# A change to a kernel

A Trainium2 kernel in raw Bass. Each change is traced through the code before it is run; then its result is given, and at the end why.

## The inputs

From the reference program:

~~~python
D_MODEL = 1024
BATCH = 1
SEQ = 256
DEPTH = 2
PLE_DIM = 256
D_MIX = D_MODEL
CONV_WIDTH = D_MIX // 4
CONV_GROUPS = 4
CONV_KERNEL = 31
SSD_WIDTH = D_MIX // 2
SSD_HEADDIM = 64
SSD_HEADS = SSD_WIDTH // SSD_HEADDIM
SSD_NGROUPS = 2
SSD_STATE = 128
SSD_CONV = 4
SSD_CHUNK = 128
MLA_HEADS = 4
MLA_NOPE_DIM = 64
MLA_ROPE_DIM = 32
MLA_V_DIM = D_MIX // 4 // MLA_HEADS
MLA_WIDTH = MLA_HEADS * MLA_V_DIM
MLA_Q_RANK = D_MODEL // 4
MLA_KV_RANK = D_MODEL // 8
ROPE_BASE = 10000.0
Q_BLOCK = 128
D_FF = 7 * D_MODEL // 2
N_EXPERTS = 8
TOP_K = 2
MOE_BLOCK = 128
N_DENSE = (DEPTH + 1) // 2
N_MOE = DEPTH // 2
CONV_IN = 2 * CONV_WIDTH
SSD_XBC = SSD_WIDTH + 2 * SSD_NGROUPS * SSD_STATE
IN_COLS = CONV_IN + SSD_WIDTH + SSD_XBC + SSD_HEADS + MLA_Q_RANK + MLA_KV_RANK + MLA_ROPE_DIM
RMS_EPS = 1e-6
LN_EPS = 1e-5
kernel_name = 'hybrid_conv_ssd_mla_moe_ple_trunk'
~~~

The reference program's inputs, by name, type and shape:

~~~text
x: float32 [1, 256, 1024]
p: float32 [2, 1, 256, 256]
positions: int32 [1, 256]
attn_norm_g: float32 [2, 1024]
w_in: float32 [2, 1024, 2472]
conv_dw_w: float32 [2, 31, 256]
conv_dw_b: float32 [2, 256]
conv_ln_g: float32 [2, 256]
conv_ln_b: float32 [2, 256]
ssd_conv_w: float32 [2, 4, 1024]
ssd_conv_b: float32 [2, 1024]
ssd_dt_bias: float32 [2, 8]
ssd_a_log: float32 [2, 8]
ssd_d: float32 [2, 8]
ssd_norm_g: float32 [2, 512]
mla_q_norm_g: float32 [2, 256]
mla_w_uq: float32 [2, 256, 384]
mla_kv_norm_g: float32 [2, 128]
mla_w_ukv: float32 [2, 128, 512]
w_out: float32 [2, 1024, 1024]
ffn_norm_g: float32 [2, 1024]
dense_w_gate: float32 [1, 1024, 3584]
dense_w_up: float32 [1, 1024, 3584]
dense_w_down: float32 [1, 3584, 1024]
moe_router: float32 [1, 1024, 8]
moe_w_gate: float32 [1, 8, 1024, 3584]
moe_w_up: float32 [1, 8, 1024, 3584]
moe_w_down: float32 [1, 8, 3584, 1024]
ple_norm_g: float32 [2, 1024]
ple_w_gate: float32 [2, 1024, 1024]
ple_w_proj: float32 [2, 256, 1024]
final_norm_g: float32 [1024]
~~~

## The kernel

This version passes the check below. Parts that the changes do not touch are left out, as marked.

~~~python
from contextlib import ExitStack
import numpy as np
import concourse.bass as bass
from concourse import mybir
F32 = mybir.dt.float32
F32R = mybir.dt.float32r
I32 = mybir.dt.int32
U32 = mybir.dt.uint32
ALU = mybir.AluOpType
ACT = mybir.ActivationFunctionType
AX = mybir.AxisListType
P = 128
D = 1024
KT = D // P
SEQ = 256
NT = SEQ // P
DEPTH = 2
PLE = 256
CONVW = 256
CK = 31
SSDW = 512
SH = 8
SHD = SSDW // SH
SG = 2
SN = 128
SCONV = 4
XBC = SSDW + 2 * SG * SN
XT = XBC // P
MH = 4
NOPE = 64
ROPE = 32
HR = ROPE // 2
VD = 64
QD = NOPE + ROPE
QRANK = 256
KVRANK = 128
FF = 3584
FB = 512
NCB = FF // FB
FKT = FF // P
NE = 8
RMS_EPS = 1e-6
LN_EPS = 1e-5
C_CONV, C_Z, C_XBC = 0, 2 * CONVW, 2 * CONVW + SSDW
C_SM = C_XBC + XBC
SMW = SH + QRANK + KVRANK + ROPE
S_CQ, S_CKV, S_KR = SH, SH + QRANK, SH + QRANK + KVRANK
B_SIZE = NT * SMW + 2 * NT * SSDW + 2 * NT * MH * QD + NT * MH * VD + 2 * MH * SEQ + 3 * SEQ
RAW_IN = (6, 7, 8, 9)
SLOTS = 7
UNIT = 2048
HIGHS = 6
LEAD, MOE_LEAD = 3, 4
HALF_K = KT // 2
OUT_ORDER = (3, 1, 2, 0)
EXPERT_UNITS = 6 * NCB
DOWN_UNITS = 2 * NCB
assert EXPERT_UNITS % SLOTS == 0 and EXPERT_UNITS % HIGHS == 0
NEG = -1e30
LIGHT = P // 2
CHUNK = 1024
NCH = -(-FF // CHUNK)
PAIRS = NE // 2
PAIR_UNITS = 2 * EXPERT_UNITS
GROUP = 4
GROUP_DOWN = GROUP // 2
GROUP_ALL = GROUP + GROUP_DOWN
GROUP_ENDS = tuple(8 * ch + 4 * u + 3 for ch in range(NCH - 1) for u in range(2)) + (25, 27, EXPERT_UNITS - 1)
DOWN0 = EXPERT_UNITS - DOWN_UNITS
def layout(parts):
    at, out = 0, {}
    for name, n in parts:
        out[name] = at
        at += n
    return out, at
CONST_PARTS = [("ident", P), ("tri", P), ("ones", P), ("group", P), ("iota", P), ("mask", 2 * P), ("inv", HR)]
LAYER_PARTS = [("g_attn", KT), ("g_ffn", KT), ("g_ple", KT), ("cw", 2 * CK), ("cb", 2), ("lng", 2), ("lnb", 2),
               ("sw", XT * SCONV), ("sb", XT), ("dtb", SH), ("alog", SH), ("dskip", SH), ("sng", SSDW // P),
               ("qg", 2), ("kvg", 1)]
CONST_AT, CONST_N = layout(CONST_PARTS)
LAYER_AT, LAYER_N = layout(LAYER_PARTS)
def trunk(nc, params, x, p, positions, w_in, w_uq, w_ukv, w_out, dense_g, dense_u, dense_d, router,
          moe_g, moe_u, moe_d, ple_g, ple_p, final_g, out):
    with ExitStack() as ctx:
        def sb(name, n, dt=F32):
            return ctx.enter_context(nc.sbuf_tensor(name, [P, n], dt))
        def sem(name):
            return ctx.enter_context(nc.semaphore(name))
        def shared(name, n, over, n_over):
            at = -(-nc.sbuf_base // 32) * 32
            buf = sb(name, n)
            return buf, nc.alloc_sbuf_tensor_at(over, [P, n_over], F32R, offset=at)
        w_hi = sb("w_hi", HIGHS * UNIT, F32R)
        ring, ring_lo = shared("ring", SLOTS * UNIT, "ring_lo", SLOTS * UNIT)
        h_b = sb("h", NT * D)
        xs_b = sb("xs", NT * D)
        xT_b, xT_r = shared("xT", 2 * NT * D, "xT_parts", 2 * NT * D)
        arena_a, arena_a_r = shared("arena_a", FKT * SEQ, "hidden_a", FKT * SEQ)
        arena_b, arena_b_r = shared("arena_b", B_SIZE, "hidden_b", B_SIZE)
        par = sb("par", CONST_N + DEPTH * LAYER_N)
        small, small_r = shared("small", 2 * MH * QD + MH * (NOPE + VD), "hidden_c", 2 * MH * QD + MH * (NOPE + VD))
        wq_b, wkv_b = small[:, 0:2 * MH * QD], small[:, 2 * MH * QD:]
        rt = sb("rt", KT * NE)
        pos_i = sb("pos_i", NT, I32)
        trig = sb("trig", 5 * NT * HR)
        tiny = sb("tiny", 418)
        counted_r = sb("counted", 8 * NE, F32R)
        tri_r = sb("tri_parts", P + 1, F32R)
        tinyi = sb("tinyi", 2 * 8, U32)
        route = sb("route", 6 * NE)
        order = sb("order", 1 + 4 * PAIRS, I32)
        psum = ctx.enter_context(nc.psum_tensor("psum", [P, 8, 512], F32))
        h = h_b[:, :].rearrange("p (t d) -> p t d", t=NT)
        xs = xs_b[:, :].rearrange("p (t d) -> p t d", t=NT)
        xT_hi = xT_r[:, 0:NT * D].rearrange("p (k s) -> p k s", k=KT)
        xT_lo = xT_r[:, NT * D:].rearrange("p (k s) -> p k s", k=KT)
        def const(name, n=P):
            return par[:, CONST_AT[name]:CONST_AT[name] + n]
        def lp(L, name, i=0, n=1):
            a = CONST_N + L * LAYER_N + LAYER_AT[name] + i
            return par[:, a:a + n]
        ident, tri, ones, group, iota = (const(n) for n in ("ident", "tri", "ones", "group", "iota"))
        mask = const("mask", 2 * P)
        class View:
            def __init__(self, buf, at, end):
                self.buf, self.at, self.end = buf, at, end
            def __call__(self, n):
                a, self.at = self.at, self.at + n
                assert self.at <= self.end, (self.at, self.end)
                return self.buf[:, a:a + n]
        va = View(arena_a, 0, FKT * SEQ)
        cpad = va(2 * (CK - 1 + SEQ)).rearrange("p (m s) -> p m s", m=2)
        xpad_f = va(XT * (SCONV - 1 + SEQ))
        xpad = xpad_f.rearrange("p (m s) -> p m s", m=XT)
        xbcT = va(XT * SEQ).rearrange("p (m s) -> p m s", m=XT)
        z = va(NT * SSDW).rearrange("p (t c) -> p t c", t=NT)
        cacc = va(2 * SEQ).rearrange("p (m s) -> p m s", m=2)
        csq = va(2 * SEQ).rearrange("p (m s) -> p m s", m=2)
        ctmp = va(4 * NT * HR)
        z_f = z.rearrange("p t c -> p (t c)")
        hT_hi = arena_a_r[:, :].rearrange("p (k s) -> p k s", k=FKT)
        hT_lo = arena_b_r[:, 0:FKT * SEQ].rearrange("p (k s) -> p k s", k=FKT)
        ehT_hi = arena_a_r[:, 0:FKT * P].rearrange("p (k s) -> p k s", k=FKT)
        ehT_lo = arena_a_r[:, FKT * P:].rearrange("p (k s) -> p k s", k=FKT)
        dec = xpad_f[:, 0:NT * SH * P].rearrange("p (t h l) -> p t h l", t=NT, h=SH)
        vb = View(arena_b, 0, B_SIZE)
        sm_f = vb(NT * SMW)
        sm = sm_f.rearrange("p (t c) -> p t c", t=NT)
        xd = vb(NT * SSDW).rearrange("p (t c) -> p t c", t=NT)
        dx = vb(NT * SSDW).rearrange("p (t c) -> p t c", t=NT)
        st = sm_f[:, 0:SSDW]
        qk_f = vb(2 * NT * MH * QD)
        qf = qk_f[:, 0:NT * MH * QD].rearrange("p (t h d) -> p t h d", t=NT, h=MH)
        kf = qk_f[:, NT * MH * QD:].rearrange("p (t h d) -> p t h d", t=NT, h=MH)
        sc = [s.rearrange("p (h k) -> p h k", h=MH) for s in (qk_f[:, 0:MH * P], qk_f[:, MH * P:3 * MH * P])]
        vs = vb(NT * MH * VD).rearrange("p (t h d) -> p t h d", t=NT, h=MH)
        qkT_f = vb(2 * MH * SEQ)
        qT = qkT_f[:, 0:MH * SEQ].rearrange("p (h s) -> p h s", h=MH)
        kT = qkT_f[:, MH * SEQ:].rearrange("p (h s) -> p h s", h=MH)
        prT_f = qkT_f[:, 0:3 * MH * P]
        cqT = vb(2 * SEQ).rearrange("p (k s) -> p k s", k=2)
        ckvT = vb(SEQ)
        cbm = cqT.rearrange("p k s -> p (k s)").rearrange("p (t g l) -> p t g l", t=NT, g=SG)
        btok = ckvT.rearrange("p (g n) -> p g n", g=SG)
        prT = [prT_f[:, 0:MH * P].rearrange("p (h b q) -> p h b q", h=MH, b=1),
               prT_f[:, MH * P:].rearrange("p (h b q) -> p h b q", h=MH, b=2)]
        YW = SSDW + MH * VD
        ytok = xs_b[:, 0:NT * YW].rearrange("p (t c) -> p t c", t=NT)
        xdd = xs_b[:, NT * YW:NT * YW + SSDW]
        yT_hi, yT_lo = xT_hi, xT_lo
        xT_halves = (z_f[:, 0:D], xs_b[:, 0:D])
        xT = [xT_halves[kt // HALF_K][:, kt % HALF_K * SEQ:kt % HALF_K * SEQ + SEQ] for kt in range(KT)]
        squares = [xs_b[:, i * 512:i * 512 + 512] for i in range(3)]
        router_squares = [dx[:, 0, :], dx[:, 1, :], xd[:, 0, :]]
        diag = xs_b[:, 3 * 512:3 * 512 + NT * P].rearrange("p (t s) -> p t s", t=NT)
# ... lines 176 to 194 left out
        def elT(kt):
            ch, n = kt // 8, 4 if kt < 24 else 2
            at = 8 * ch + kt % 8 % n * 2 + kt % 8 // n
            return elT_f[:, at * LIGHT:at * LIGHT + LIGHT]
# ... lines 199 to 206 left out
        parked = nc.dram_tensor("parked", (P, 2 * NT * 512), F32).ap()
# ... lines 208 to 235 left out
        STEPS = 2 * NE
# ... lines 237 to 278 left out
            def __init__(self):
                self.full = [sem(f"full{b}") for b in range(8)]
                self.free = [sem(f"free{b}") for b in range(8)]
                self.count = [0] * 8
                self.uses = {}
            def fill(self, pe, name, b):
                if self.count[b]:
                    pe.wait_ge(self.free[b], self.count[b])
                self.count[b] += 1
                self.uses[name] = (b, self.count[b])
                return psum[:, b, :]
            def is_full(self, name):
                return self.full[self.uses[name][0]]
            def filled(self, eng, name):
                b, n = self.uses[name]
                eng.wait_ge(self.full[b], n)
                return psum[:, b, :]
            def is_free(self, name):
                return self.free[self.uses[name][0]]
            def taken(self, name):
                b, n = self.uses[name]
                return self.free[b], n
# ... lines 301 to 309 left out
        MOE_USED = EXPERT_UNITS - len(GROUP_ENDS)
        HT_FILLS = FKT // 4
        SCATTER = (4, 7, 7, 7)
        LAST_SCATTER = (4, 7, 0, 1)
        LIGHT_G, LIGHT_U = (1, 0, 1, 0), (3, 2, 3, 2)
        def position(c):
            if c < DOWN0:
                return c // GROUP * GROUP_ALL + c % GROUP
            j = c - DOWN0
            return j // GROUP_DOWN * GROUP_ALL + GROUP + j % GROUP_DOWN
        def unit_at(half, p):
            n, r = divmod(p, GROUP_ALL)
            if r < GROUP:
                return half, n * GROUP + r
            return 1 - half, DOWN0 + n * GROUP_DOWN + r - GROUP
        ROUND = [[unit_at(half, p) for p in range(EXPERT_UNITS)] for half in range(2)]
        assert all(position(c) == p for half in range(2) for p, (k, c) in enumerate(ROUND[half]))
        def is_start(i, c):
            return isinstance(i, int) and i == 0 and c < DOWN0
        def ch_done(i, ch):
            return i * NCH + ch + 1
        def hT_done(i, n):
            return i * HT_FILLS + n + 1
        def sc_done(i, n):
            return i * 4 + n + 1
        def xg_done(i, half):
            return i * 2 + half + 1
        def d_done(i, half):
            return i * 2 + half + 1
        def light_bank(i):
            return 5 if isinstance(i, int) and i == 0 else 1
        def step_done(i, k):
            return i * 2 + k + 1
        def turn_of(i, c):
            return i * EXPERT_UNITS + S0 + c
        def ring_of(half, p):
            return N0 - DOWN_UNITS + half * EXPERT_UNITS + p
        def ring_heavy(c, start=False):
            return N0 + c if start else ring_of(0 if c < DOWN0 else 1, position(c))
        def ring_light(c):
            return ring_of(1 if c < DOWN0 else 0, position(c))
        def light_round(i, c):
            return i if c < DOWN0 else i + 1
        def by_cols(w, c0, n=SEQ):
            return [(w.rearrange("(k p) n -> p k n", p=P)[:, :, c0:c0 + n], KT, n)]
        def by_rows(w, c0, n=512):
            v = w.rearrange("(k p) n -> p k n", p=P)
            return [(v[:, i * HALF_K:(i + 1) * HALF_K, c0:c0 + n], HALF_K, n) for i in range(2)]
        def whole_rows(w, i):
            return [(w.rearrange("(k p) n -> p k n", p=P)[:, 2 * i:2 * i + 2, :], 2, D)]
        def layer_front(L):
            wi, wo = w_in[L], w_out[L]
            return (sum((by_cols(wi, C_CONV + SEQ * i) for i in range(2)), []) + by_rows(wi, C_SM, SMW)
                    + sum((by_cols(wi, C_XBC + SEQ * i) for i in range(4)), []) + by_rows(wi, C_Z)
                    + sum((whole_rows(wo, i) for i in OUT_ORDER), []))
        def layer_ple(L):
            return whole_rows(ple_p[L], 0) + by_rows(ple_g[L], 0) + by_rows(ple_g[L], 512)
        def expert_unit(g, u, d, c):
            if c >= DOWN0:
                return whole_rows(d, c - DOWN0)[0]
            if c >= 24:
                return by_rows(g if c < 26 else u, (NCH - 1) * CHUNK)[c % 2]
# ... lines 372 to 374 left out
        def swiglu_unit(g, u, d, c):
            if c < 4 * NCB:
                return by_rows(g if c % 4 < 2 else u, (c // 4) * FB)[c % 2]
            return whole_rows(d, c - 4 * NCB)[0]
        FRONT = layer_front(0)
        NF = len(FRONT)
# ... lines 381 to 387 left out
        EXACT = [g in RAW_IN or g - FRONT1 in RAW_IN for g in range(N0)]
        TURN = [g - sum(EXACT[:g]) for g in range(N0)]
        PARTED = [g for g in range(N0) if not EXACT[g]]
        S0 = len(PARTED)
        def turn(g):
            return S0 + g - N0 if g >= N0 else TURN[g]
        def raw(g, n=UNIT):
            return ring[:, (g % SLOTS) * UNIT:(g % SLOTS) * UNIT + n]
        def high(g, n=UNIT):
            a = turn(g) % HIGHS * UNIT
            return w_hi[:, a:a + n]
        def heavy_high(c):
            a = (S0 + c) % HIGHS * UNIT
            return w_hi[:, a:a + UNIT]
        def low(g, n=UNIT):
            return ring_lo[:, (g % SLOTS) * UNIT:(g % SLOTS) * UNIT + n]
        def landed(g, i=0):
            return i * (16 * PAIR_UNITS // SLOTS) + 16 * (g // SLOTS + 1)
# ... lines 406 to 408 left out
        def _(pe):
# ... lines 410 to 427 left out
            def product(o, a, b, first, final):
                mm(o, a[0], b[0], start=first, stop=False)
                mm(o, a[0], b[1], start=False, stop=False)
                return mm(o, a[1], b[0], start=False, stop=final)
            def at(parts, *index):
                return tuple(x[index] for x in parts)
            ALLP = slice(None)
# ... lines 435 to 449 left out
            def wait_xT(kt):
                if kt // 2 in xT_banks:
                    pe.wait_ge(*xT_banks.pop(kt // 2))
# ... lines 453 to 491 left out
            def tokens_by_channels(keys, bs, n, between=None):
                for i in range(2):
                    half_product(keys, bs, n, i, None if i else between)
            def transpose_half(L, half):
                transpose_x(("n", 3 * L + 1), lambda t, half: banks.taken(("o", L, t, half)), 2, (2 * half, 2 * half + 1))
# ... lines 497 to 735 left out
            def embedding(L, w, half, t, b):
                o = banks.fill(pe, ("pp", L, half, t), b)
                for k in range(2):
                    last = product(o, at((pT_hi[L], pT_lo[L]), ALLP, k, slice(t * P, t * P + P)),
                                   at(w, ALLP, k, slice(half * 512, half * 512 + 512)), k == 0, k == 1)
                last.then_inc(banks.is_full(("pp", L, half, t)), 1)
# ... lines 742 to 857 left out
            def heavy_down(i, j):
                c = DOWN0 + j
                pe.wait_ge(lo_ready, turn_of(i, c) + 1)
                w = tuple(b.rearrange("p (k n) -> p k n", k=2) for b in (heavy_high(c), low(ring_heavy(c))))
# ... lines 862 to 873 left out
            def halves_of(b, x, w, n, first, final):
                for half in range(2):
                    last = mm(psum[half * LIGHT:half * LIGHT + LIGHT, b, 0:n], x, w[:, half * n:half * n + n],
                              start=first, stop=final)
                return last
# ... lines 879 to 896 left out
            def light_down(i, j, tail=False):
                g = ring_light(DOWN0 + j) if not tail else N0 - DOWN_UNITS + j
                pe.wait_ge(loaded[g % SLOTS], landed(g, i + 1))
                if j == 0 and tail:
# ... lines 901 to 934 left out
            def heavy_up(i):
                behind = not (isinstance(i, int) and i == 0)
                for k, c in ROUND[0]:
                    if k:
                        if behind:
                            light_down(i - 1, c - DOWN0)
                        continue
                    heavy_in(i, c)
# ... lines 943 to 951 left out
            def light_up(i, last=False):
                behind = not (isinstance(i, int) and i == 0)
                for k, c in ROUND[1]:
                    if k:
                        light_in(i, c)
                        if c in (25, 26) and not last:
                            if c == 25:
                                pe.wait_ge(lg_free, ch_done(i, 2))
                            else:
                                pe.wait_ge(lu_free, ch_done(i, 2))
                            for kt in range(4):
                                gather(i + 1, 0, kt + 4 * (c - 25))
                        continue
                    j = c - DOWN0
                    heavy_down(i, j)
                    if j == 0:
                        heavy_hidden(i, 6)
                    elif j == 1 and behind:
                        spread_gates(i - 1, 1)
                    elif j in (3, 7, 11, 13):
                        light_hidden(i, (3, 7, 11, 13).index(j))
                    elif j in (5, 9) and behind:
                        scatter_two(i - 1, 2 + (j - 5) // 4)
                    if j == 11:
                        spread_gates(i, 0)
# ... lines 977 to 1009 left out
            def after_unit(c, k):
                pe.wait_ge(lo_ready, turn_of(n_iter, c) + 1)
                return tuple(b.rearrange("p (k n) -> p k n", k=k) for b in (high(N0 + c), low(N0 + c)))
            def last_x(half):
                transpose_x(("n", 3 * DEPTH - 1), lambda t, half: (sc_free, sc_done(n_iter - 1, 2 * half + t)), 4,
                            (2 * half, 2 * half + 1))
# ... lines 1016 to 1037 left out
        def count_used(c):
            return sum(1 for n in range(c + 1) if n not in GROUP_ENDS)
# ... lines 1040 to 1053 left out
        def reader_at(r, half, p):
            first = isinstance(r, int) and r == 0
            if p < 0 and half:
                return heavy_reader(0, DOWN0 + p) if first else reader_at(r, 0, p + EXPERT_UNITS)
            if p < 0:
                return last_reader[N0 + p] if first else reader_at(r - 1, 1, p + EXPERT_UNITS)
# ... lines 1060 to 1065 left out
        def tail_back(n_iter, j, back):
            if j >= back:
                return light_reader(n_iter - 1, DOWN0 + j - back)
            return reader_at(n_iter, 0, j - back)
        def high_reader(i, c):
            if c >= HIGHS:
                return heavy_reader(i, c - HIGHS)
            if isinstance(i, int) and i == 0:
                return last_reader[PARTED[S0 + c - HIGHS]]
            return heavy_reader(i - 1, EXPERT_UNITS + c - HIGHS)
        @block.sync
        def _(sp):
            def load(g, src, k, n):
                sp.dma_start(raw(g, k * n).rearrange("p (k n) -> p k n", k=k), src).then_inc(loaded[g % SLOTS], 16)
# ... lines 1080 to 1087 left out
            def expert(at):
                which = order[0:1, at:at + 1] if isinstance(at, int) else order[0:1, bass.ds(at, 1)]
                ex = sp.value_load(which, min_val=0, max_val=NE - 1)
                return tuple(w[0, bass.ds(ex, 1)].rearrange("a k n -> (a k) n") for w in (moe_g, moe_u, moe_d))
            def beside(i, half, up, down):
                for p, (k, c) in enumerate(ROUND[half]):
                    sp.wait_ge(*reader_at(i, half, p - SLOTS))
                    load(ring_of(half, p), *expert_unit(*(up if c < DOWN0 else down), c))
            def pair(i):
                heavy, light_before = expert(i * 2 + 1), expert(i * 2)
                beside(i, 0, heavy, light_before)
                beside(i, 1, expert(i * 2 + 2), heavy)
            first = expert(1)
            for c in range(DOWN0):
                sp.wait_ge(*reader_at(0, 0, c - SLOTS))
                load(N0 + c, *expert_unit(*first, c))
# ... lines 1104 to 1112 left out
            for j in range(DOWN_UNITS):
                sp.wait_ge(*tail_back(n_iter, j, SLOTS))
                load(N0 - DOWN_UNITS + j, *expert_unit(*last, DOWN0 + j))
            for c, u in enumerate(after_moe):
                sp.wait_ge(*tail_back(n_iter, DOWN_UNITS + c, SLOTS))
# ... lines 1118 to 1153 left out
        def _(act):
            A = nc.scalar.activation
            def split(g):
                act.wait_ge(loaded[g % SLOTS], landed(g))
                if turn(g) >= HIGHS:
                    act.wait_ge(*last_reader[PARTED[turn(g) - HIGHS]])
                A(high(g, sizes[g]), raw(g, sizes[g]), ACT.Copy).then_inc(hi_ready, 1)
            def moe_split(i, c, g, landing):
                act.wait_ge(loaded[g % SLOTS], landing)
                act.wait_ge(*high_reader(i, c))
                A(heavy_high(c), raw(g), ACT.Copy).then_inc(hi_ready, 1)
            warmings = [0]
            def warm_up():
                warmings[0] += 1
                A(warm, const("ones", 1), ACT.Sqrt).then_inc(table_in, 1)
            def warmed():
                act.wait_ge(table_in, warmings[0])
# ... lines 1171 to 1177 left out
            def norm(k, quarters, squared=0):
                if k:
                    warm_up()
                for i in range(squared, 4):
                    square(k, i, quarters)
                roots(k, quarters)
# ... lines 1184 to 1199 left out
            def take_pT(L):
                o = banks.filled(act, ("pT", L))
                A(pT_hi[L], o.rearrange("p (k s) -> p k s", k=2), ACT.Copy).then_inc(p_hi_ready, 1)
            def park(half, t):
                o = banks.filled(act, ("pp", 1, half, t))
                a = (2 * half + t) * 512
                A(parking[:, a:a + 512], o, ACT.Copy).then_inc(banks.is_free(("pp", 1, half, t)), 1)
# ... lines 1207 to 1249 left out
                def silu_xbc(m0, m1):
                    for m in range(m0, m1):
                        if m % 2 == 0:
                            act.wait_ge(xtap_ready, 4 * L + m // 2 + 1)
                        A(xbcT[:, m, :], xbcT[:, m, :], ACT.Silu, bias=lp(L, "sb", m)).then_inc(xbc_ready, 1)
# ... lines 1255 to 1339 left out
            for L in range(DEPTH):
# ... lines 1341 to 1363 left out
                        last.then_inc(banks.is_free((("n", 3 * L + 1), 2 * half)), 1)
                if L == 0:
                    split(f + 2)
                else:
                    park(0, 0)
                roots(3 * L + 1, o_added)
                if L == 0:
                    act.wait_ge(rstd_ready, 1)
                    h_done = [(t, half, banks.taken(("d", t, half))) for t, half in quarters]
                    for c in range(EXPERT_UNITS):
                        cb = c // 4
                        if c < 4 * NCB and c % 4 == 1:
                            for t in range(NT):
                                o = banks.filled(act, ("g", cb, t))
                                if cb:
                                    act.wait_ge(*banks.taken(("u", cb - 1, t)))
                                A(dsg[:, t, :], o, ACT.Silu, scale=rstd[:, t:t + 1]).then_inc(banks.is_free(("g", cb, t)), 1)
                        if c < EXPERT_UNITS - 1:
                            split(f + c + LEAD)
                        if (4 < c < 4 * NCB and c % 4 == 1) or c == 4 * NCB:
                            for t in range(NT):
                                o = banks.filled(act, ("hT", cb - 1, t))
                                A(hT_hi[:, 4 * cb - 4:4 * cb, t * P:t * P + P],
                                  o.rearrange("p (k s) -> p k s", k=4), ACT.Copy).then_inc(h_hi_ready, 1)
                else:
                    act.wait_ge(rstd_ready, 2 * L + 1)
                    act.wait_ge(dv_ready, 1)
                    for t in range(NT):
                        last = A(ev[:, t:t + 1], dv[:, t:t + 1], ACT.Exp, scale=rstd[:, t:t + 1])
                    last.then_inc(ev_ready, 1)
                    park(0, 1)
                    park(1, 0)
                    park(1, 1)
                    act.wait_ge(flag_ready, 2)
                    before_last = act.value_load(order[0:1, 0:1], min_val=PAIRS - 2, max_val=2 * PAIRS - 2)
                    last_pair, n_iter = before_last + 1, before_last + 2
                    def take_heavy(i, half):
                        act.wait_ge(xg_full, xg_done(i, half))
                        A(xg_hi[:, 4 * half:4 * half + 4, :],
                          psum[:, (1, 3)[half], :].rearrange("p (k s) -> p k s", k=4), ACT.Copy).then_inc(moe_x_hi, 1)
                    def take_light(i):
                        act.wait_ge(lxg_full, i + 1)
                        A(xl_f, psum[:, light_bank(i), :], ACT.Copy).then_inc(lx_ready, 1)
                    def silu(i, ch):
                        act.wait_ge(g_full, ch_done(i, ch))
                        if ch:
                            act.wait_ge(u_free, ch_done(i, ch - 1))
                        n = CHUNK if ch < NCH - 1 else 512
                        A(sg_f[:, 0:n], psum[:, 0:n // 512, :].rearrange("p b c -> p (b c)"), ACT.Silu).then_inc(
                            g_free, 1)
                    def light_silu(i, ch):
                        act.wait_ge(lg_full, ch_done(i, ch))
                        if ch:
                            act.wait_ge(lu_free, ch_done(i, ch - 1))
                        n = 512 if ch < NCH - 1 else 256
                        A(light_s[:, 0:n], psum[:, LIGHT_G[ch], 0:n], ACT.Silu).then_inc(lg_free, 1)
                    def light_hi(i, ch):
                        act.wait_ge(lT_full, ch_done(i, ch))
                        n = 512 if ch < NCH - 1 else 256
                        A(elT_f[:, ch * 512:ch * 512 + n], psum[:, 4, 0:n], ACT.Copy).then_inc(lT_ready, 1)
                    def take_gates(i, k, b=7):
                        act.wait_ge(selgT_full, step_done(i, k))
                        A(selgT_f[k], psum[:, b, 0:NT * P], ACT.Copy).then_inc(selgT_ready, 1)
                    def heavy_hi(i, r):
                        act.wait_ge(hT_full, hT_done(i, r))
                        A(ehT_hi[:, 4 * r:4 * r + 4, :], psum[:, (4, 7)[r % 2], :].rearrange("p (k s) -> p k s", k=4),
                          ACT.Copy).then_inc(heavy_h_hi, 1)
                    def take_heavy_y(i):
                        for half in range(2):
                            act.wait_ge(d_full, d_done(i, half))
                            A(heavy_y[:, half * 512:half * 512 + 512], psum[:, 5 + half, :], ACT.Copy).then_inc(
                                ysb_ready, 1)
                    def take_light_y(i, b=5):
                        act.wait_ge(ld_full, i + 1)
                        A(light_y, psum[:, b, :], ACT.Copy).then_inc(ly_ready, 1)
                    take_heavy(0, 0)
                    act.wait_ge(loaded[N0 % SLOTS], landed(N0))
                    act.wait_ge(*last_reader[PARTED[turn(N0) - HIGHS]])
                    A(high(N0)[:, 0:CHUNK], raw(N0)[:, 0:CHUNK], ACT.Copy).then_inc(first_hi, 1)
                    A(high(N0)[:, CHUNK:], raw(N0)[:, CHUNK:], ACT.Copy).then_inc(hi_ready, 1)
                    split(N0 + 1)
                    take_heavy(0, 1)
                    take_light(0)
                    split(N0 + 2)
                    split(N0 + 3)
                    def split_at(i, half, p):
                        if p >= EXPERT_UNITS:
                            i, half, p = (i, 1, p - EXPERT_UNITS) if half == 0 else (i + 1, 0, p - EXPERT_UNITS)
                        k, c = ROUND[half][p]
                        if k == 0:
                            g = ring_of(half, p)
                            moe_split(i, c, g, landed(g, i))
                    def heavy_up(i):
                        start = isinstance(i, int) and i == 0
                        for p, (k, c) in enumerate(ROUND[0]):
                            if p == 0 and not start:
                                take_heavy_y(i - 1)
                                light_hi(i - 1, NCH - 1)
                            if k == 0:
                                if c == 26 and not start:
                                    take_light(i)
                                if c in (10, 18, 26):
                                    heavy_hi(i, 2 * (c // 8) - 2)
                                elif c in (11, 19, 27):
                                    heavy_hi(i, 2 * (c // 8) - 1)
                                if c in (3, 11, 19, 25):
                                    silu(i, c // 8)
                                if start and c + MOE_LEAD < DOWN0:
                                    g = ring_heavy(c + MOE_LEAD, True)
                                    moe_split(i, c + MOE_LEAD, g, landed(g))
                            if not start:
                                split_at(i, 0, p + MOE_LEAD)
                    def light_up(i, last=False):
                        behind = not (isinstance(i, int) and i == 0)
                        for p, (k, c) in enumerate(ROUND[1]):
                            before = ROUND[1][p - 1] if p else None
                            if p == 0 and behind:
                                take_light_y(i - 1)
                            if before == (0, DOWN0):
                                heavy_hi(i, 6)
                            elif before == (0, DOWN0 + 1) and behind:
                                take_gates(i - 1, 1)
                            elif before in ((0, DOWN0 + 3), (0, DOWN0 + 7), (0, DOWN0 + 11)):
                                light_hi(i, (before[1] - DOWN0) // 4)
                                if before[1] == DOWN0 + 11:
                                    take_gates(i, 0)
                            elif before in ((1, 3), (1, 11), (1, 19), (1, 25)):
                                light_silu(i, before[1] // 8)
                            if (k, c) == (1, 26) and not last:
                                take_heavy(i + 1, 0)
                            elif (k, c) == (1, 27) and not last:
                                take_heavy(i + 1, 1)
                            if not last or p + MOE_LEAD < EXPERT_UNITS:
                                split_at(i, 1, p + MOE_LEAD)
                    def last_downs(i):
                        take_heavy_y(i)
                        light_hi(i, NCH - 1)
                        for j in range(DOWN_UNITS):
                            if j == 9:
                                take_gates(i, 1, 5)
                            if j == DOWN_UNITS - MOE_LEAD:
                                after_split(i + 1, 0)
                        take_light_y(i, 2)
                    def after_split(n, c):
                        moe_split(n, c, N0 + c, landed(N0 + c, n))
                    heavy_up(0)
                    for i in range(PAIRS - 2):
                        light_up(i)
                        heavy_up(i + 1)
                    with act.Fori(PAIRS - 3, before_last) as before:
                        light_up(before + 1)
                        heavy_up(before + 2)
                    light_up(last_pair, last=True)
                    last_downs(last_pair)
                    h_done = [(t, half, (sc_free, sc_done(n_iter - 1, 2 * half + t))) for half in range(2) for t in range(NT)]
                if L:
                    for half in range(2):
                        after_split(n_iter, 1 + half)
                        take_xT(3 * L + 2, L, "g_ple", (2 * half, 2 * half + 1))
                else:
                    take_pT(L)
                    take_xT(3 * L + 2, L, "g_ple")
                    split(f + EXPERT_UNITS + 2)
                warm_up()
                for i in range(4):
                    square(3 * L + 2, i, h_done)
                roots(3 * L + 2, h_done)
                act.wait_ge(rstd_ready, 2 * L + 2)
                h_added = [(t, half, (h_ready, 4 * L + 2 * half + t + 1)) for half in range(2) for t in range(NT)]
                def first_half_squares():
                    for i in range(2):
                        square(3 * L + 3, i, h_added)
                def gates(half):
                    for t in range(NT):
                        if L == DEPTH - 1 and half and t:
                            square(3 * DEPTH, 2, h_added)
                        o = banks.filled(act, ("pg", L, half, t))
                        buf = sg if half == 0 else hs
                        A(buf[:, t, :], o, ACT.Sigmoid, scale=rstd[:, t:t + 1]).then_inc(banks.is_free(("pg", L, half, t)), 1)
                f = NF + EXPERT_UNITS
                if L == 0:
                    split(f + 3)
                    gates(0)
                    split(f + 4)
                    first_half_squares()
                    split(FRONT1)
                    gates(1)
                else:
                    after_split(n_iter, 3)
                    gates(0)
                    first_half_squares()
                    gates(1)
            norm(3 * DEPTH, h_added, squared=3)
        @block.vector
        def _(dve):
            V = nc.vector
            steps = [0]
            def step(ins):
                steps[0] += 1
                ins.then_inc(dve_step, 1)
                dve.wait_ge(dve_step, steps[0])
            def means_of(k, by_half=False):
                for t in range(NT):
                    i = t if by_half else 2 * t
                    dve.wait_ge(sumsq, 4 * k + i + 1)
                    V.tensor_scalar(ms[:, t:t + 1], ss[:, 2 * t:2 * t + 1], 1.0 / D, RMS_EPS, ALU.mult,
                                    ALU.add).then_inc(ms_ready, 1)
            def rstd_of(k):
                dve.wait_ge(rms_ready, NT * (k + 1))
                if k % 3:
                    V.reciprocal(rstd, rms).then_inc(rstd_ready, 1)
                    dve.wait_ge(rstd_ready, k - k // 3)
                else:
                    step(V.reciprocal(rstd, rms))
            def diagonals():
                for t in range(NT):
                    V.tensor_scalar(diag[:, t, :], ident, rstd[:, t:t + 1], None, ALU.mult).then_inc(xs_ready, 1)
            def f32(v):
                return v.bitcast(F32)
            def split(g):
                dve.wait_ge(hi_ready, turn(g) + 1)
                V.tensor_tensor(low(g, sizes[g]), raw(g, sizes[g]), f32(high(g, sizes[g])),
                                ALU.subtract).then_inc(lo_ready, 1)
            def moe_split(i, c, g):
                dve.wait_ge(hi_ready, turn_of(i, c) + 1)
                V.tensor_tensor(low(g), raw(g), f32(heavy_high(c)), ALU.subtract).then_inc(lo_ready, 1)
            def rest(lo, exact, hi, gain=None):
                if gain is None:
                    return V.tensor_tensor(lo, exact, f32(hi), ALU.subtract)
                return V.scalar_tensor_tensor(out=lo, in0=exact, scalar=gain, in1=f32(hi), op0=ALU.mult,
                                              op1=ALU.subtract)
# ... lines 1595 to 1602 left out
            def join_xT(L):
                dve.wait_ge(*banks.taken((("n", 3 * L), 3)))
                for half, o in enumerate(xT_halves):
                    kts = slice(half * HALF_K, half * HALF_K + HALF_K)
                    V.tensor_tensor(o.rearrange("p (k s) -> p k s", k=HALF_K), f32(xT_hi[:, kts, :]), f32(xT_lo[:, kts, :]),
                                    ALU.add).then_inc(exact_ready, 1)
            def bc(v, n):
                return v.unsqueeze(len(v.shape)).to_broadcast(list(v.shape) + [n])
            def heads(v, n=SH):
                return v.rearrange("p (h d) -> p h d", h=n)
# ... lines 1613 to 1883 left out
            def take_pT(L):
                dve.wait_ge(p_hi_ready, L + 1)
                o = banks.filled(dve, ("pT", L))
                rest(pT_lo[L], o.rearrange("p (k s) -> p k s", k=2), pT_hi[L]).then_inc(banks.is_free(("pT", L)), 1)
            def experts():
# ... lines 1889 to 1902 left out
                def pairs(v):
                    return v.rearrange("p (t e) -> p t e", t=NT)
                def each(v):
                    return v.unsqueeze(2).to_broadcast([P, NT, NE])
# ... lines 1907 to 1919 left out
                def across(v, n):
                    return v.unsqueeze(1).to_broadcast([P, n, NE])
                def sort(v0, n):
                    rows = slice(v0, v0 + n)
                    step(V.tensor_tensor(picked[:, rows], where.unsqueeze(1).to_broadcast([P, n, NE, NE]),
                                         table[:, rows].unsqueeze(2).to_broadcast([P, n, NE, NE]), ALU.mult))
                    step(V.tensor_reduce(ranked[:, rows], picked[:, rows], AX.X, ALU.add))
# ... lines 1927 to 1943 left out
                def by_step(t, b, buf):
                    return buf[:, t, b * NE:b * NE + NE].rearrange("p (i k) -> p i k", k=2)
# ... lines 1946 to 1949 left out
                def column(buf, t, i, k):
                    return buf[:, t, 2 * i + k:2 * i + k + 1] if isinstance(i, int) else buf[:, t, bass.ds(i * 2 + k, 1)]
                def build_sel(i, k):
                    n = LIGHT if k else P
                    for t in range(NT):
                        last = V.tensor_scalar(sel[:, t, 0:n], iota[:, 0:n], column(slot_of, t, i, k),
                                               rstd[:, t:t + 1], ALU.is_equal, ALU.mult)
                    last.then_inc(sel_ready, 1)
                def build_selg(i, k):
                    if k or not (isinstance(i, int) and i == 0):
                        dve.wait_ge(selgT_full, step_done(i, k) - 1)
                    for t in range(NT):
                        at, gate = column(slot_of, t, i, k), column(gate_of, t, i, k)
                        if k:
                            last = V.tensor_scalar(selg[:, t, :].rearrange("p (r s) -> p r s", r=2),
                                                   iota[:, 0:LIGHT].unsqueeze(1).to_broadcast([P, 2, LIGHT]),
                                                   at, gate, ALU.is_equal, ALU.mult)
                        else:
                            last = V.tensor_scalar(selg[:, t, :], iota, at, gate, ALU.is_equal, ALU.mult)
                    last.then_inc(selg_ready, 1)
                def take_heavy(i, half):
                    dve.wait_ge(moe_x_hi, xg_done(i, half))
                    kts = slice(4 * half, 4 * half + 4)
                    rest(xg_lo[:, kts, :], psum[:, (1, 3)[half], :].rearrange("p (k s) -> p k s", k=4),
                         xg_hi[:, kts, :]).then_inc(xg_free, 1)
                def gated(i, ch):
                    dve.wait_ge(g_free, ch_done(i, ch))
                    dve.wait_ge(u_full, ch_done(i, ch))
                    n = CHUNK if ch < NCH - 1 else 512
                    V.tensor_tensor(hs_f[:, 0:n], psum[:, 2:2 + n // 512, :].rearrange("p b c -> p (b c)"),
                                    sg_f[:, 0:n], ALU.mult).then_inc(u_free, 1)
                def light_gated(i, ch):
                    dve.wait_ge(lg_free, ch_done(i, ch))
                    dve.wait_ge(lu_full, ch_done(i, ch))
                    if ch:
                        dve.wait_ge(lT_full, ch_done(i, ch - 1))
                    n = 512 if ch < NCH - 1 else 256
                    V.tensor_tensor(light_h[:, 0:n], psum[:, LIGHT_U[ch], 0:n], light_s[:, 0:n], ALU.mult).then_inc(
                        lu_free, 1)
                def heavy_rest(i, r):
                    dve.wait_ge(heavy_h_hi, hT_done(i, r))
                    rest(ehT_lo[:, 4 * r:4 * r + 4, :], psum[:, (4, 7)[r % 2], :].rearrange("p (k s) -> p k s", k=4),
                         ehT_hi[:, 4 * r:4 * r + 4, :]).then_inc(hT_free, 1)
                def add_back(i, n, banks_of=SCATTER, nth=None):
                    t, half = divmod(n, 2)
                    dve.wait_ge(sc_full, sc_done(i, n if nth is None else nth))
                    v = h[:, t, half * 512:half * 512 + 512]
                    V.tensor_tensor(v, v, psum[:, banks_of[n], :], ALU.add).then_inc(sc_free, 1)
                build_sel(0, 0)
                sort(3, 1)
                step(V.scalar_tensor_tensor(out=mx, in0=ranked[:, 3, 0:1], scalar=float(LIGHT - P),
                                            in1=ranked[:, 3, PAIRS:PAIRS + 1], op0=ALU.add, op1=ALU.max))
                step(V.tensor_scalar(mx, mx, LIGHT + 0.5, float(PAIRS), ALU.is_gt, ALU.mult))
                V.tensor_scalar(order[:, 0:1], mx, float(PAIRS - 2), None, ALU.add).then_inc(flag_ready, 1)
                dve.wait_ge(ev_ready, 1)
                step(V.tensor_scalar(g1, ev, 1.0, None, ALU.add))
                step(V.reciprocal(g1, g1))
                step(V.tensor_tensor(g2, ev, g1, ALU.mult))
                V.tensor_tensor(pairs(o1), pairs(o1), each(g1), ALU.mult)
                step(V.tensor_tensor(pairs(o2), pairs(o2), each(g2), ALU.mult))
                step(V.tensor_tensor(table[:, 4:6, :], pairs(o1), pairs(o2), ALU.add))
                sort(4, 2)
                for t in range(NT):
                    rank = ranked[:, t, :].rearrange("p (k i) -> p i k", k=2)
                    for k in range(2):
                        V.tensor_scalar(by_step(t, 1, slot_of)[:, :, k], rank[:, :, k],
                                        -1.0 - (LIGHT if k else P), None, ALU.add)
                    gate = ranked[:, 2 * NT + t, :].rearrange("p (k i) -> p i k", k=2)
                    for b in range(2):
                        V.tensor_copy(by_step(t, b, gate_of), gate)
                dve.wait_ge(flag_ready, 2)
                before_last = dve.value_load(order[0:1, 0:1], min_val=PAIRS - 2, max_val=2 * PAIRS - 2)
                last_pair, n_iter = before_last + 1, before_last + 2
                take_heavy(0, 0)
                dve.wait_ge(xg_full, xg_done(0, 1))
                build_sel(0, 1)
                dve.wait_ge(first_hi, 1)
                V.tensor_tensor(low(N0)[:, 0:CHUNK], raw(N0)[:, 0:CHUNK], f32(high(N0)[:, 0:CHUNK]),
                                ALU.subtract).then_inc(first_lo, 1)
                dve.wait_ge(hi_ready, S0 + 1)
                V.tensor_tensor(low(N0)[:, CHUNK:], raw(N0)[:, CHUNK:], f32(high(N0)[:, CHUNK:]),
                                ALU.subtract).then_inc(lo_ready, 1)
                split(N0 + 1)
                take_heavy(0, 1)
                split(N0 + 2)
                split(N0 + 3)
                def split_at(i, half, p):
                    if p >= EXPERT_UNITS:
                        i, half, p = (i, 1, p - EXPERT_UNITS) if half == 0 else (i + 1, 0, p - EXPERT_UNITS)
                    k, c = ROUND[half][p]
                    if k == 0:
                        moe_split(i, c, ring_of(half, p))
                def heavy_up(i):
                    start = isinstance(i, int) and i == 0
                    for p, (k, c) in enumerate(ROUND[0]):
                        if k == 0:
                            if c == 8 and not start:
                                build_selg(i - 1, 1)
                            if c == 5 and not start:
                                build_sel(i, 1)
                            elif c in (7, 15, 23):
                                gated(i, c // 8)
                            elif c in (11, 19, 27):
                                if start and c == 19:
                                    dve.wait_ge(parked_out, 16)
                                heavy_rest(i, 2 * (c // 8) - 2)
                            elif c in (12, 20):
                                heavy_rest(i, 2 * (c // 8) - 1)
                            if c == 27:
                                gated(i, NCH - 1)
                            if not start and c in (14, 15):
                                add_back(i - 1, c - 14)
                            if start and c + MOE_LEAD < DOWN0:
                                moe_split(i, c + MOE_LEAD, ring_heavy(c + MOE_LEAD, True))
                            if c == 27:
                                heavy_rest(i, 5)
                        if not start:
                            split_at(i, 0, p + MOE_LEAD)
                def light_up(i, last=False):
                    behind = not (isinstance(i, int) and i == 0)
                    for p, (k, c) in enumerate(ROUND[1]):
                        before = ROUND[1][p - 1] if p else None
                        if before == (0, DOWN0):
                            heavy_rest(i, 6)
                        elif before == (0, DOWN0 + 5) and behind:
                            add_back(i - 1, 2)
                        elif before == (0, DOWN0 + 9) and behind:
                            add_back(i - 1, 3)
                        elif before in ((1, 7), (1, 15), (1, 23), (1, 27)):
                            light_gated(i, before[1] // 8)
                        if (k, c) == (1, 9):
                            build_selg(i, 0)
                        elif (k, c) == (1, 13) and not last:
                            build_sel(i + 1, 0)
                        elif (k, c) == (1, 27) and not last:
                            take_heavy(i + 1, 0)
                        elif (k, c) == (0, DOWN0 + DOWN_UNITS - 1) and not last:
                            take_heavy(i + 1, 1)
                        if not last or p + MOE_LEAD < EXPERT_UNITS:
                            split_at(i, 1, p + MOE_LEAD)
                def after_split(n, c):
                    moe_split(n, c, N0 + c)
                def last_downs(i):
                    build_selg(i, 1)
                    after_split(i + 1, 0)
                heavy_up(0)
                for i in range(PAIRS - 2):
                    light_up(i)
                    heavy_up(i + 1)
                with dve.Fori(PAIRS - 3, before_last) as before:
                    light_up(before + 1)
                    heavy_up(before + 2)
                light_up(last_pair, last=True)
                last_downs(last_pair)
                for nth, n in enumerate((0, 2, 1, 3)):
                    add_back(n_iter - 1, n, LAST_SCATTER, nth)
                return n_iter
            V.memset(eps_rms, RMS_EPS)
            V.memset(eps_ln, LN_EPS).then_inc(eps_ready, 1)
            n_iter = None
            for L in range(DEPTH):
                f = NF + L * FRONT1
                means_of(3 * L, L > 0)
                rstd_of(3 * L)
                if L == 0:
                    dve.wait_ge(params_in, 16)
                diagonals()
                split(f - NF)
                take_xT(3 * L, L, "g_attn")
                for g in range(1, 4):
                    split(f - NF + g)
                join_xT(L)
                mixers(L)
                take_columns(L, 1)
                if L == 0:
                    split(f + 2)
                means_of(3 * L + 1, by_half=True)
                rstd_of(3 * L + 1)
                if L == 0:
                    for c in range(EXPERT_UNITS):
                        cb = c // 4
                        if c < EXPERT_UNITS - 1:
                            split(f + c + LEAD)
                        if c < 4 * NCB and c % 4 == 3:
                            for t in range(NT):
                                dve.wait_ge(*banks.taken(("g", cb, t)))
                                o = banks.filled(dve, ("u", cb, t))
                                V.scalar_tensor_tensor(out=dhs[:, t, :], in0=o, scalar=rstd[:, t:t + 1],
                                                       in1=dsg[:, t, :], op0=ALU.mult, op1=ALU.mult).then_inc(
                                                           banks.is_free(("u", cb, t)), 1)
                        if (4 < c < 4 * NCB and c % 4 == 1) or c == 4 * NCB:
                            for t in range(NT):
                                dve.wait_ge(h_hi_ready, NT * (cb - 1) + t + 1)
                                o = banks.filled(dve, ("hT", cb - 1, t))
                                w = (slice(None), slice(4 * cb - 4, 4 * cb), slice(t * P, t * P + P))
                                rest(hT_lo[w], o.rearrange("p (k s) -> p k s", k=4), hT_hi[w]).then_inc(
                                    banks.is_free(("hT", cb - 1, t)), 1)
                    for t in range(NT):
                        for half in range(2):
                            o = banks.filled(dve, ("d", t, half))
                            v = h[:, t, half * 512:half * 512 + 512]
                            V.tensor_tensor(v, v, o, ALU.add).then_inc(banks.is_free(("d", t, half)), 1)
                else:
                    n_iter = experts()
                if L == 0:
                    take_pT(L)
                if L == 0:
                    take_xT(3 * L + 2, L, "g_ple")
                    split(f + EXPERT_UNITS + 2)
                else:
                    for half in range(2):
                        take_xT(3 * L + 2, L, "g_ple", (2 * half, 2 * half + 1))
                        moe_split(n_iter, 1 + half, N0 + 1 + half)
                means_of(3 * L + 2, by_half=L > 0)
                rstd_of(3 * L + 2)
                embed(L, n_iter)
            k = 3 * DEPTH
            means_of(k, by_half=True)
            rstd_of(k)
            dve.wait_ge(gfin_in, 16)
            for t in range(NT):
                for c in (slice(0, 512), slice(512, D)):
                    V.scalar_tensor_tensor(out=xs[:, t, c], in0=h[:, t, c], scalar=rstd[:, t:t + 1], in1=gfin[:, c],
                                           op0=ALU.mult, op1=ALU.mult).then_inc(out_ready, 1)
def _constants():
# ... lines 2175 to 2179 left out
    parts = [np.eye(P), i[:, None] <= i[None, :], np.ones((P, P)), group, np.tile(i, (P, 1)), mask,
             np.tile(inv, (P, 1))]
    return [a.astype(np.float32) for a in parts]
def _by_partition(a):
    a = np.asarray(a)
    return np.moveaxis(a.reshape(a.shape[:-1] + (-1, P)), -1, 0)
def _spread(a):
    return np.broadcast_to(np.asarray(a)[None], (P,) + np.asarray(a).shape)
def kernel(**inputs):
# ... lines 2189 to 2209 left out
    args = [nc.dram_tensor("in_" + n, a.shape, mybir.dt.from_np(a.dtype), kind="ExternalInput").ap()
            for n, a in arrays.items()]
    out = nc.dram_tensor("out", (1, SEQ, D), F32, kind="ExternalOutput").ap()
# ... lines 2213 to 2216 left out
~~~

## The check

Each version is built for the chip and then run in the instruction-level simulator with its race detector on. The run must end, and the outputs must be finite and agree with the reference within bounds. A version can fail by a data race, a semaphore race, a deadlock, NaN or inf, wrong values, a read of memory that it has not written, or a refusal by the build. The simulator fills memory that was never written with NaN and refuses most reads of bytes that still belong to an earlier tile.

## Change 1, to the kernel above

~~~diff
--- before.py
+++ after.py
@@ -62,7 +62,7 @@
 NCH = -(-FF // CHUNK)
 PAIRS = NE // 2
 PAIR_UNITS = 2 * EXPERT_UNITS
-GROUP = 4
+GROUP = 2
 GROUP_DOWN = GROUP // 2
 GROUP_ALL = GROUP + GROUP_DOWN
 GROUP_ENDS = tuple(8 * ch + 4 * u + 3 for ch in range(NCH - 1) for u in range(2)) + (25, 27, EXPERT_UNITS - 1)
~~~

### Trace

1. One hunk: `GROUP = 4` becomes `GROUP = 2`. By derivation `GROUP_DOWN` goes from 2 to 1 and `GROUP_ALL` from 6 to 3. This touches `position`, `unit_at`, `ROUND`, `ring_heavy`, `ring_light`, and the order in which SP, PE, ACT and DVE walk the MoE units. Affected resources are the ring slots, `w_hi`, `hi_ready`, `lo_ready` and every hook keyed on a neighbour in `ROUND`.

2. Build arithmetic: EXPERT_UNITS = 42, DOWN_UNITS = 14, DOWN0 = 28. `position(27)` = 13*3+1 = 40, and for j = 13 it is 13*3+2 = 41. `unit_at(half, 2)` gives (1-half, 28) and `unit_at(half, 41)` gives (1-half, 41). The map is a bijection on 0..41, so the printed assert holds. 42 is still divisible by SLOTS = 7 and HIGHS = 6.

3. Order: six positions used to hold U U U U D D and now hold U U D U U D. Odd down units keep their places (j = 1 at 5, j = 3 at 11, j = 11 at 35). Even ones move two earlier: j = 0 goes from 4 to 2, and j = 12 from 40 to 38. Up units 4n+2 and 4n+3 move one later.

4. Do the bank-7 hooks clash? In `light_up`, `spread_gates(i - 1, 1)` is at j = 1, the scatters at j = 5 and 9, and `spread_gates(i, 0)` at j = 11. All are odd, hence at their old positions. `build_selg(i, 0)` at (1, 9) is position 13, still between 5 and 35. The printed order holds; the bodies of these PE helpers are left out.

5. Does `turn_of(i, c)` still match production order? Heavy units run c = 0..27 in `ROUND[0]` and 28..41 in `ROUND[1]`, so the numbering is monotone, provided that every unit is split exactly once.

6. Is every unit split once at the start? Before the loops ACT handles N0 (one `hi_ready` increment, from the second half) and N0+1..N0+3. In `heavy_up(0)` it runs `if start and c + MOE_LEAD < DOWN0`, covering c = 4..27. The general prefetch is `if not start: split_at(i, 0, p + MOE_LEAD)`, so it does not run for i = 0. After `heavy_up(0)`, `hi_ready` can reach S0+28. DVE has the same structure, and `lo_ready` reaches S0+28.

7. Next comes `light_up(0)`. Both engines call `split_at(i, 1, p + MOE_LEAD)` from p = 0, so the first position considered is 4. Positions 0..3 of `ROUND[1]` are now (1,0), (1,1), (0,28), (1,2). With the old group they were four light units, which need no split. The heavy unit (0,28) at position 2 is thus skipped by both engines for i = 0.

8. Does another line split it? `heavy_up(i)` for i > 0 would, through p + 4 = 44, i.e. position 2 of the next half. For i = 0 that call is guarded away. The `last_downs` lines printed split unit 0 after MoE, not this one. No printed path splits (0,28) for i = 0.

9. First trips of `light_up(0)`:
 - PE runs light units at p = 0 and 1, then at p = 2 enters `heavy_down(0, 0)`, whose first wait is `lo_ready` >= `turn_of(0, 28) + 1` = S0+29. The count is S0+28.
 - ACT at p = 0 looks at position 4, (1,3), and does nothing. At p = 1 it looks at position 5, (0,29). The load needs `reader_at(0, 1, -2)` = heavy reader 26, and the high slot needs heavy reader 23; both belong to units PE has passed. ACT brings `hi_ready` to S0+29. At p = 2 it meets light position 6. At p = 3 `before == (0, DOWN0)` fires `heavy_hi(0, 6)`, waiting on `hT_full` for fill 6.
 - DVE at p = 1 runs `moe_split(0, 29, ...)` and waits for `hi_ready` >= S0+30. The count is S0+29.

10. Can any of the three move? Fill 6 comes from `heavy_hidden(i, 6)`, which PE issues after `heavy_down(i, j)` when j = 0. PE therefore needs DVE's increment, DVE needs one more from ACT, and ACT's next split (position 8, at p = 4) lies behind `heavy_hi(0, 6)`. ACT needs PE. The Trainium skill describes ACT and DVE queues as strict FIFO and matmuls as completing in program order, so nothing overtakes. The cycle closes on every schedule.

11. Could a race precede it? ACT's write for c = 29 waits on the high reader, and SP's loads wait on `reader_at`; no unordered printed access arises by then. The start/light boundary depended on a first group of at least MOE_LEAD = 4 up units, and it now has 2. The certain fault is a missing split of heavy down unit 0 in pair 0, so the forecast is a deadlock among PE, DVE and ACT at the start of `light_up(0)`.

Verdict before the run: it deadlocks (chance of passing: 2 in 100).

### Result

The version deadlocked.

~~~text
DeadlockException: Deadlock detected!
simulate(): machine quiescent with 11 timeline(s) still parked — deadlock:
  Core 0: PE waits for DVE, DVE waits for ACT, ACT waits for PE.
  The program has branches, so an instruction said to be still to come may never run.
  Core 0: PE is stuck at I-3295 (EventSemaphore, just before kernel.py:429): lo_ready (Sem108) is 96 and must be >= 97. DVE I-12046 (TensorTensor, kernel.py:1589) would add 1, but DVE is stuck at it; 142 more instructions would add to it.
  Core 0: DVE is stuck at I-12046 (TensorTensor, kernel.py:1589): hi_ready (Sem107) is 97 and must be >= 98. ACT I-9902 (Activation, kernel.py:1164) would add 1, but comes 2 instructions after I-9899, where ACT is stuck; 141 more instructions would add to it.
  Core 0: ACT is stuck at I-9899 (Activation, kernel.py:1429): hT_full (Sem209) is 6 and must be >= 7. PE I-3313 (Matmult, kernel.py:924) would add 1, but comes 17 instructions after I-3295, where PE is stuck; 21 more instructions would add to it.
  Core 0: SP is stuck at I-7324 
~~~

## Trying a fix

Steps 7 to 10 found this fault. PE's `lo_ready` 96 against 97 is the missing split of (0, 28); DVE's `hi_ready` 97 against 98 belongs to (0, 29), and ACT's `hT_full` 6 against 7 to fill 6. SP's line is cut. A repair must split (0, 28) on both engines.

~~~diff
--- before.py
+++ after.py
@@ -1472,5 +1472,5 @@
                                     g = ring_heavy(c + MOE_LEAD, True)
                                     moe_split(i, c + MOE_LEAD, g, landed(g))
-                            if not start:
+                            if not start or p + MOE_LEAD >= EXPERT_UNITS:
                                 split_at(i, 0, p + MOE_LEAD)
                     def light_up(i, last=False):
@@ -2064,5 +2064,5 @@
                             if c == 27:
                                 heavy_rest(i, 5)
-                        if not start:
+                        if not start or p + MOE_LEAD >= EXPERT_UNITS:
                             split_at(i, 0, p + MOE_LEAD)
                 def light_up(i, last=False):
~~~

In `heavy_up(0)`, positions 38 to 41 now look into `ROUND[1]`; only p = 40 finds a heavy unit, (0, 28). Both counts reach S0+29 before `light_up(0)`, and the load and high slot wait on heavy readers 23 and 22, already passed. The risk is in later pairs: unit 28 is now split before `take_light_y(i - 1)` empties bank 5, so `heavy_down` must wait for that by itself, in lines left out. Chance of passing: 73 in 100.

The patched version passed the check.

The pass confirms that splitting (0, 28) at p = 40 on both engines cures the fault in the simulator (no chip run). No wait is dropped or added beyond that unit's own, and `GROUP = 2` stays whole. The forecast's "so `heavy_down` must wait for that by itself" guesses at left-out lines: an earlier PE wait would serve too, and the run does not tell which one orders bank 5.

## Why change 1 failed

The rule is the code's own semaphore arithmetic: each heavy unit must be split once on ACT and once on DVE before PE counts on it. The original kernel had the same guards, but its first group of four light units filled positions 0 to 3, exactly `MOE_LEAD`. The hang-debugging page of the Trainium skill lists unsatisfiable waits as a cause of hangs, so a chip would hang as well (not run).

The trace in hindsight. The trace's forecast was right, and steps 7, 9 and 10 decide it and hold. The message settles step 8's doubt, whether an unprinted line splits the unit, and step 5's proviso that every unit is split once: it is not. Step 11's remark on earlier races leans on `reader_at`, whose body is partly left out. Step 4 likewise left the PE helper bodies open, and the patched version shows no fault there in the simulator.

To carry over. When a change reorders an interleaved schedule that is consumed with a fixed lookahead, list the first `MOE_LEAD` positions after each boundary between the special start and the general loop. Check that each unit there needing preparation is prepared exactly once.
